# A change to a kernel

A Trainium2 kernel in Tile. Each change is traced through the code before it is run; then its result is given, and at the end why.

## The inputs

From the reference program:

~~~python
D_MODEL = 2048
BATCH = 1
SEQ = 256
DEPTH = 1
CHUNK = 64
HG_HEADS = 8
HG_DK = 128
HG_DV = 128
HG_WIDTH = HG_HEADS * HG_DV
AT_HEADS = 16
AT_DH = 64
AT_WIDTH = AT_HEADS * AT_DH
LEFT_CHUNKS = 8
BAND = (LEFT_CHUNKS + 1) * CHUNK
REL_CLIP = 256
N_REL = 2 * REL_CLIP + 1
D_FF = 4 * D_MODEL
N_BRANCH = 2
EPS = 1e-6
D_IN = 4 * HG_WIDTH + 3 * AT_WIDTH + N_BRANCH * D_MODEL
SPLIT_POINTS = (HG_WIDTH, 2 * HG_WIDTH, 3 * HG_WIDTH, 4 * HG_WIDTH,
                4 * HG_WIDTH + AT_WIDTH, 4 * HG_WIDTH + 2 * AT_WIDTH, 4 * HG_WIDTH + 3 * AT_WIDTH)
GRID_W = 64
GM_GROUPS = 8
GM_HEAD = 128
GM_WIDTH = GM_GROUPS * GM_HEAD
CHUNK_2 = 128
NA_HEADS = 16
NA_HEAD_DIM = 64
NA_WIDTH = NA_HEADS * NA_HEAD_DIM
NA_KR = 8
NA_KC = 16
IN_COLS = 2 * GM_WIDTH + 3 * NA_WIDTH + N_BRANCH * D_MODEL
D_FF_2 = 5504
CONV_W = 3
RMS_EPS = 1e-6
LN_EPS = 1e-5
NEG_INF = -1e30
_drawn_inputs = setup_inputs
def setup_inputs(seed=0):
    out = dict(first_inputs(seed))
    for name, value in second_inputs(seed + 1).items():
        if name != "x":
            out[name + "_2"] = value
    return out
def setup_inputs(seed=0):
    import zlib
    import numpy as np
    out = dict(_drawn_inputs(seed))
    spreads = {}
    factors = {'hg_norm_w': 6.794,
     'rel_bias': 5.947,
     'norm_mix_w': 4.459,
     'gm_ln_b_2': 8.0,
     'conv_b_2': 8.0,
     'norm_mlp_w': 8.0}
    for name, (base, spread) in spreads.items():
        noise = np.random.default_rng([zlib.crc32(name.encode()), seed]).standard_normal(out[name].shape)
        drawn = base * np.exp(spread * noise) if base else spread * noise
        out[name] = __import__('jax').numpy.asarray(drawn.astype(out[name].dtype))
    for name, factor in factors.items():
        out[name] = (out[name] * factor).astype(out[name].dtype)
    return out
~~~

## The kernel

This version passes the check below. Parts that the changes do not touch are left out, as marked.

~~~python
import numpy as np
from contextlib import ExitStack
import concourse.bass as bass
import concourse.tile as tile
from concourse import mybir
F32 = mybir.dt.float32
F32R = mybir.dt.float32r
U8 = mybir.dt.uint8
AF = mybir.ActivationFunctionType
ALU = mybir.AluOpType
AX = mybir.AxisListType
PSUM = bass.MemoryType.PSUM
P = 128
T = 256
D = 2048
KT = D // P
NFF1 = 8192 // P
NFF2 = 5504 // P
EPS = 1e-6
LN_EPS = 1e-5
NEG = -1e30
GATES_AHEAD = 2
WARM = 10
HALF = 1024
CHUNK = 8
FF2_CHUNKS = [8, 8, 8, 8, 7, 2, 2]
CV = {}
# ... lines 28 to 33 left out
CV_W = _at
class Half:
    def __init__(self, src, n, emit):
        self.src, self.n, self.emit = src, n, emit
class Builder:
    AHEAD = 3
    DMA_AHEAD = 6
    def __init__(self, ctx, tc, io):
        self.tc, self.nc, self.io = tc, tc.nc, io
        pool = lambda name, bufs, **k: ctx.enter_context(tc.tile_pool(name=name, bufs=bufs, **k))
# ... lines 44 to 60 left out
    def name(self, s):
        self.serial += 1
        return f"{s}_{self.serial}"
    def big(self, s, dt=F32, shape=(P, 8, T)):
        return self.big_p.tile(list(shape), dt, tag="big", name=self.name(s))
    def h4(self, s, shape):
        return self.h4_p.tile(list(shape), F32, tag="h4", name=self.name(s))
    def mid(self, s, shape=(P, 512)):
        return self.mid_p.tile(list(shape), F32, tag="mid", name=self.name(s))
    def t256(self, s):
        return self.t_p.tile([P, T], F32, tag="t", name=self.name(s))
    def col(self, s, n=2):
        return self.s_p.tile([P, n], F32, tag="s", name=self.name(s))
    def sm(self, s):
        return self.sm_p.tile([P, 512], F32, tag="sm", name=self.name(s))
    def cv(self, name, i=0):
        at, _ = CV[name]
        return self.cvec[:, at + i : at + i + 1]
    def parts(self, name, n):
        return [self.big_p.tile([P, 4, 2, T], F32R, tag="big", name=self.name(name)) for _ in range(n // 4)]
    def split(self, hi, lo, src, scale=None):
        nc = self.nc
        if scale is None:
            nc.scalar.activation(hi, src, AF.Copy)
            nc.vector.tensor_tensor(lo, src, hi.bitcast(F32), ALU.subtract)
        else:
            nc.scalar.activation(hi, src, AF.Copy, scale=scale)
            nc.vector.scalar_tensor_tensor(out=lo, in0=src, scalar=scale, in1=hi.bitcast(F32),
                                           op0=ALU.mult, op1=ALU.subtract)
    def split_x(self, tiles, m, src, scale=None, n=1):
        t, j = tiles[m // 4], m % 4
        if n == 1:
            self.split(t[:, j, 0, :], t[:, j, 1, :], src, scale)
        else:
            self.split(t[:, j : j + n, 0, :], t[:, j : j + n, 1, :], src, scale)
    def add(self, x):
        self.prog.append(x)
    def mm3(self, out, wh, wl, x, start, stop):
        nc = self.nc
        both = x.rearrange("p a t -> p (a t)")
        if stop:
            nc.tensor.matmul(out[:, :T], lhsT=wl, rhs=x[:, 0, :], start=False, stop=False)
            nc.tensor.matmul(out, lhsT=wh, rhs=both, start=start, stop=True)
        else:
            nc.tensor.matmul(out, lhsT=wh, rhs=both, start=start, stop=False)
            nc.tensor.matmul(out[:, :T], lhsT=wl, rhs=x[:, 0, :], start=False, stop=False)
    def unit_b(self, arr, u, x, evict, delay=1, small=False):
        box = {}
        def emit(i):
            def go(wh, wl):
                if i == 0:
                    box["ps"] = self.sm("mms") if small else self.mm_p.tile([P, 512], F32, tag="mm", name=self.name("mm"))
                ps = box["ps"]
                for j in range(8):
                    kt = 8 * i + j
                    w = slice(j * P, (j + 1) * P)
                    self.mm3(ps, wh[:, w], wl[:, w], x(kt), kt == 0, kt == 15)
                if i == 1:
                    self.later(delay, lambda: evict(ps))
            return go
        return [Half(arr[2 * u + i], HALF, emit(i)) for i in range(2)]
    def units(self, units, wave=0):
        for i in range(2):
            for u in units[:wave]:
                self.add(u[i])
        for u in units[wave:]:
            self.add(u[0])
            self.add(u[1])
    def group(self, srcs, n_k, x, evict, delay=1, small=False):
        box = {}
        def emit(i, n):
            def go(wh, wl):
                nc = self.nc
                if i == 0:
                    box["ps"] = [self.sm("mma") if small else self.mm_p.tile([P, 512], F32, tag="mm", name=self.name("mma"))
                                 for _ in range(2)]
                for j in range(n):
                    kt = 2 * i + j
                    xt = x(kt)
                    w = slice(j * 512, (j + 1) * 512)
                    for tt in range(2):
                        ps = box["ps"][tt]
                        ts = slice(tt * P, (tt + 1) * P)
                        nc.tensor.matmul(ps, lhsT=xt[:, 1, ts], rhs=wh[:, w], start=kt == 0, stop=False)
                        nc.tensor.matmul(ps, lhsT=xt[:, 0, ts], rhs=wh[:, w], start=False, stop=False)
                        nc.tensor.matmul(ps, lhsT=xt[:, 0, ts], rhs=wl[:, w], start=False, stop=kt == n_k - 1)
                if 2 * i + n == n_k:
                    self.later(delay, lambda: evict(box["ps"]))
            return go
        for i, src in enumerate(srcs):
            n = min(2, n_k - 2 * i)
            self.add(Half(src, n * 512, emit(i, n)))
    def to_features(self, z):
        out = []
        for half in range(2):
            ps = self.sm("tr")
            for j in range(2):
                for tt in range(2):
                    c = (2 * half + j) * P
                    self.nc.tensor.transpose(ps[:, j * T + tt * P : j * T + (tt + 1) * P], z[tt][:, c : c + P], self.ident)
            out.append(ps)
        return out
    def split_features(self, tiles, m, ps, scale=None):
        src = ps.rearrange("p (m t) -> p m t", m=2)
        if scale is not None:
            t = self.mid("sf")
            for j in range(2):
                self.nc.scalar.activation(t[:, j * T : (j + 1) * T], ps[:, j * T : (j + 1) * T], AF.Copy, scale=scale(m + j))
            src = t.rearrange("p (m t) -> p m t", m=2)
        self.split_x(tiles, m, src, n=2)
    def sum_squares(self, out, src):
        junk = self.mid("sq")
        self.nc.scalar.activation(junk, src, AF.Square, accum_out=out)
    def joined(self, ps, r=None):
        nc = self.nc
        t, z = self.t256("t"), self.t256("z")
        nc.scalar.activation(t, ps[:, T:], AF.Copy)
        nc.vector.tensor_tensor(z, ps[:, :T], t, ALU.add)
        if r is not None:
            nc.vector.tensor_tensor(z, z, r, ALU.mult)
        return z
    def later(self, ticks, fn):
        self.due.append((self.tick + ticks, fn))
    def start_bg(self, gen, period=1.0, phases=1):
        self.bgs.append([gen, period, -1.0, phases, False])
    def step_bg(self):
        for b in list(self.bgs):
            if b[2] >= 0 and b[2] // b[1] != (b[2] - 1) // b[1]:
                if next(b[0], self) is self:
                    self.bgs.remove(b)
                b[4] = b[3] == 2
            b[2] += 1
    def step_bg_second(self):
        for b in list(self.bgs):
            if b[4]:
                b[4] = False
                if next(b[0], self) is self:
                    self.bgs.remove(b)
    def drain_bg(self):
        while self.bgs:
            self.flush(self.tick + 1)
            for b in list(self.bgs):
                if next(b[0], self) is self:
                    self.bgs.remove(b)
    def flush(self, tick):
        self.active = [g for g in self.active if next(g, self) is not self]
        now = [fn for at, fn in self.due if at <= tick]
        self.due = [d for d in self.due if d[0] > tick]
        for fn in now:
            g = fn()
            if g is not None and next(g, self) is not self:
                self.active.append(g)
    def run(self):
        nc = self.nc
        halves = [x for x in self.prog if isinstance(x, Half)]
        raws, parts = {}, {}
        def dma(i, part=None):
            if i < len(halves):
                h = halves[i]
                if not part:
                    raws[i] = self.raw_p.tile([P, HALF], F32, tag="raw", name=self.name("raw"))
                s = slice(0, h.n) if part is None else slice(512 * part, 512 * part + 512)
                nc.sync.dma_start(raws[i][:, s], h.src[:, s])
        def prep(i, part=None):
            if i < len(halves):
                if not part:
                    wh = self.w_p.tile([P, HALF], F32R, tag="wh", name=self.name("wh"))
                    wl = self.w_p.tile([P, HALF], F32R, tag="wl", name=self.name("wl"))
                    parts[i] = (wh, wl)
                wh, wl = parts[i]
                s = slice(0, halves[i].n) if part is None else slice(512 * part, 512 * part + 512)
                self.split(wh[:, s], wl[:, s], raws[i][:, s])
                if part != 0:
                    raws.pop(i)
# ... lines 235 to 252 left out
    def square(self, src, scale=None):
        sq = self.t256("sq")
        self.nc.scalar.activation(sq, src, AF.Square, **({} if scale is None else {"scale": scale}))
        return sq
    def add_square(self, key, sq, first, engine=None):
        acc = self.st[key]
        if first:
            (engine or self.nc.gpsimd).tensor_copy(acc, sq)
        else:
            (engine or self.nc.gpsimd).tensor_tensor(acc, acc, sq, ALU.add)
    def new_acc(self, key):
        self.st[key] = self.r_p.tile([P, T], F32, tag="acc", name=self.name("acc"), bufs=2)
    def row(self, s):
        return self.r_p.tile([P, T], F32, tag="r", name=self.name(s))
    def over_features(self, acc):
        ps = self.sm("rs")
        self.nc.tensor.matmul(ps[:, :T], lhsT=self.ones, rhs=acc, start=True, stop=True)
        return ps
    def rsqrt_eps(self, out, src, scale, preload=True):
        if preload:
            self.nc.scalar.preload_act_table_set("natural_log_exp_and_others")
        self.nc.scalar.activation(out, src, AF.Ln, scale=scale, bias=self.eps)
        self.nc.scalar.activation(out, out, AF.Exp, scale=-0.5)
    def newton(self, y, x):
        nc = self.nc
        t = self.t256("nw")
        nc.vector.tensor_tensor(t, y, y, ALU.mult)
        nc.vector.scalar_tensor_tensor(out=t, in0=t, scalar=-0.5, in1=x, op0=ALU.mult, op1=ALU.mult)
        nc.vector.scalar_tensor_tensor(out=y, in0=t, scalar=1.5, in1=y, op0=ALU.add, op1=ALU.mult)
    def make_r(self, acc, preload=True):
        ps = self.over_features(acc)
        yield
        r, x = self.row("rstd"), self.t256("ms")
        self.rsqrt_eps(r, ps[:, :T], 1.0 / D, preload)
        self.nc.vector.tensor_scalar(x, ps[:, :T], 1.0 / D, EPS, ALU.mult, ALU.add)
        self.newton(r, x)
        self.st["R"] = r
    def rows_to_cols(self, r):
        nc = self.nc
        ps = self.sm("rc")
        for tt in range(2):
            nc.tensor.matmul(ps[:, tt : tt + 1], lhsT=r[0:1, tt * P : (tt + 1) * P], rhs=self.ones[0:1, 0:1],
                             start=True, stop=True)
        yield
        c = self.r_p.tile([P, 2], F32, tag="rc", name=self.name("rcol"), bufs=2)
        nc.vector.tensor_copy(c, ps[:, 0:2])
        self.st["rc"] = c
    def rsqrt_cols(self, y, x, preload=True):
        nc = self.nc
        self.rsqrt_eps(y, x, 1.0, preload)
        nc.vector.tensor_scalar(x, x, EPS, None, ALU.add)
        t = self.col("nw", x.shape[-1])
        nc.vector.tensor_tensor(t, y, y, ALU.mult)
        nc.vector.scalar_tensor_tensor(out=t, in0=t, scalar=-0.5, in1=x, op0=ALU.mult, op1=ALU.mult)
        nc.vector.scalar_tensor_tensor(out=y, in0=t, scalar=1.5, in1=y, op0=ALU.add, op1=ALU.mult)
    def mean_square(self, ss):
        x = self.col("ms")
        self.nc.vector.tensor_reduce(out=x, in_=ss, op=ALU.add, axis=AX.X)
        self.nc.vector.tensor_scalar(x, x, 1.0 / D, None, ALU.mult)
        return x
    def cols_to_row(self, c):
        nc = self.nc
        diag, ps = self.t256("diag"), self.sm("row")
        for tt in range(2):
            s = slice(tt * P, (tt + 1) * P)
            nc.vector.tensor_scalar(diag[:, s], self.ident, c[:, tt : tt + 1], None, ALU.mult)
        yield
        nc.tensor.matmul(ps[:, :T], lhsT=self.ones, rhs=diag, start=True, stop=True)
        yield
        r = self.row("R")
        nc.vector.tensor_copy(r, ps[:, :T])
        self.st["R"] = r
    def begin(self, dma, prep):
        nc, io, st = self.nc, self.io, self.st
        const = lambda name, shape, dt=F32: self.const.tile(shape, dt, name=name)
        self.cvec = const("cvec", [P, CV_W])
        self.ones = const("ones", [P, P])
        self.eps = const("eps", [P, 1])
        self.ident = const("ident", [P, P])
        self.masks = const("masks", [P, 6, P], U8)
# ... lines 333 to 338 left out
        part = lambda a, at, n: a[at // 8][:, at % 8 : at % 8 + n, :]
        def load(a, n, engine=nc.sync):
            engine.dma_start(part(x, a, n), io["xT"][:, a : a + n, :])
        def scaled(a, n):
            for kt in range(a, a + n):
                nc.scalar.activation(part(xg, kt, 1), part(x, kt, 1), AF.Copy, scale=self.cv("norm_mix_w", kt))
        def split_scaled(kt):
            hi, lo = (st["x"][kt // 4][:, kt % 4, i, :] for i in range(2))
            src, g = x[kt // 8][:, kt % 8, :], self.cv("norm_mix_w", kt)
            nc.vector.tensor_scalar(hi, src, g, None, ALU.mult)
            nc.vector.scalar_tensor_tensor(out=lo, in0=src, scalar=g, in1=hi.bitcast(F32), op0=ALU.mult, op1=ALU.subtract)
        def split(a, n):
            hi, lo = (st["x"][a // 4][:, a % 4 : a % 4 + n, i, :] for i in range(2))
            nc.vector.tensor_copy(hi, part(xg, a, n))
            nc.vector.tensor_tensor(lo, part(xg, a, n), hi.bitcast(F32), ALU.subtract)
# ... lines 354 to 384 left out
        sq = [self.big("xsq") for _ in range(2)]
        a = [part(sq, 4 * q, 4).rearrange("p k t -> p (k t)") for q in range(4)]
        def squares():
# ... lines 388 to 391 left out
            for q in range(4):
                nc.scalar.activation(part(sq, 4 * q, 4), part(x, 4 * q, 4), AF.Square)
                if q:
                    nc.vector.tensor_tensor(a[0], a[0], a[q], ALU.add)
# ... lines 396 to 400 left out
            yield
            nc.gpsimd.tensor_copy(self.masks, m)
            nc.gpsimd.memset(self.scan, 1.0)
            nc.gpsimd.memset(self.scan[:, 0:1], 0.0)
            nc.gpsimd.memset(self.scan[:, P : P + 1], 0.0)
        self.active.append(squares())
    def x_of(self, key):
        st = self.st
        return lambda kt: st[key][kt // 4][:, kt % 4]
    def ev(self, key, h, scale=None):
        nc, st = self.nc, self.st
        def go(ps):
            if h == 0:
                st[key] = self.big(key)
            out = st[key][:, h, :]
            t = self.t256("t")
            nc.scalar.activation(t, ps[:, T:], AF.Copy)
            nc.vector.tensor_tensor(t, ps[:, :T], t, ALU.add)
            if scale is None:
                nc.vector.tensor_tensor(out, t, st["R"], ALU.mult)
            else:
                nc.vector.scalar_tensor_tensor(out=out, in0=t, scalar=scale, in1=st["R"], op0=ALU.mult, op1=ALU.mult)
        return go
    def ev_a(self, key, n):
        nc, st = self.nc, self.st
        def go(ps):
            if n == 0:
                st[key] = self.big(key, shape=(P, 2, 1024))
            for tt in range(2):
                nc.vector.tensor_scalar(st[key][:, tt, n * 512 : (n + 1) * 512], ps[tt], st["rc"][:, tt : tt + 1], None, ALU.mult)
        return go
    def set(self, key):
        self.add(lambda: self.st.__setitem__(key, True))
    def first(self):
        nc, io, st = self.nc, self.io, self.st
        w = io["w_in"]
        x = self.x_of("x")
        def chain():
            yield from self.make_r(st.pop("acc"))
            yield
            yield from self.rows_to_cols(st["R"])
        b = lambda key, name, h, scale=None, delay=1: self.unit_b(w[key], h, x, self.ev(name, h, scale), delay)
        self.add(lambda: self.later(6, chain))
        self.units([self.unit_b(w["hf"], h, x, self.ev("zf", h), max(1, 3 - h), h in (4, 5)) for h in range(8)], wave=6)
        self.add(lambda: self.start_bg(self.hg_gate()))
        self.units([b("hq", "zq", h) for h in range(8)])
        self.add(lambda: self.start_bg(self.hg_scores(), 2))
        for n in range(2):
            self.group([w["hi"][8 * n + i] for i in range(8)], KT, x, self.ev_a("hv", n))
        self.units([b("hg", "zg", h) for h in range(8)])
        self.set("hg_in")
        self.units([b("aq", "aq", h, 0.125) for h in range(8)])
        self.units([b("ak", "ak", h) for h in range(8)])
        for n in range(2):
            self.group([w["av"][8 * n + i] for i in range(8)], KT, x, self.ev_a("av", n))
        self.add(lambda: self.start_bg(self.attention(P), 1.4, 2))
        self.merge(w["ga"], w["gb"], io["w_br"], x)
        self.out_proj(io["w_out"], io["xt"], "norm_mlp_w")
        self.ffn1()
    def hg_gate(self):
        nc, st = self.nc, self.st
        yield
        l0, l1 = self.cvec[:, CV["lb0"][0] : CV["lb0"][0] + 8], self.cvec[:, CV["lb1"][0] : CV["lb1"][0] + 8]
        mx, e0, e1 = self.col("mx", 8), self.col("e0", 8), self.col("e1", 8)
        lb = self.const.tile([P, 8], F32, name="lb")
        omlb = self.const.tile([P, 8], F32, name="omlb")
        nc.vector.tensor_tensor(mx, l0, l1, ALU.max)
        nc.vector.tensor_tensor(e0, l0, mx, ALU.subtract)
# ... lines 469 to 479 left out
        for h in range(8):
            nc.vector.tensor_scalar(zf[:, h, :], zf[:, h, :], omlb[:, h : h + 1], lb[:, h : h + 1], ALU.mult, ALU.add)
            if h == 3:
                yield
        kk = st["kk"] = self.big("kk")
        yield
        nc.vector.tensor_scalar(kk, zf, -1.0, 1.0, ALU.mult, ALU.add)
        nc.scalar.activation(zf, zf, AF.Ln)
        b = st["b"] = self.big("b")
        yield
        yield
# ... lines 491 to 494 left out
    def hg_scores(self):
        nc, st = self.nc, self.st
        yield
        zq = st.pop("zq")
        q = st["q"] = self.big("q")
        for i in range(2):
            nc.scalar.activation(q[:, 4 * i : 4 * i + 4, :], zq[:, 4 * i : 4 * i + 4, :], AF.Sigmoid)
        yield
        for i in range(2):
            s = slice(4 * i, 4 * i + 4)
            nc.vector.scalar_tensor_tensor(out=q[:, s, :].rearrange("p h t -> p (h t)"), in0=zq[:, s, :].rearrange("p h t -> p (h t)"),
                                           scalar=float(P) ** -0.5, in1=q[:, s, :].rearrange("p h t -> p (h t)"), op0=ALU.mult, op1=ALU.mult)
            yield
        kk, b = st["kk"], st["b"]
        sc0 = st["sc0"] = self.big("sc0")
        sc1 = st["sc1"] = self.big("sc1", shape=(P, 8, P))
        nc.gpsimd.memset(sc0[:, :, 0:P], 0.0)
        nc.gpsimd.memset(sc1, 0.0)
        def prepare(B, g):
            hs = slice(4 * g, 4 * g + 4)
# ... lines 515 to 527 left out
        def scale(pre):
            e, ev_, kv, qv = pre
            nc.vector.tensor_tensor(ev_[:, :, 0, :], ev_[:, :, 0, :], kv[:, :, 0, :], ALU.mult)
            nc.vector.tensor_tensor(ev_[:, :, 1, :], ev_[:, :, 1, :], qv[:, :, 1, :], ALU.mult)
        def products(B, g, e):
            if B == P:
                ps = self.sm("sc")
                for hh in range(4):
                    nc.tensor.matmul(ps[:, hh * P : (hh + 1) * P], lhsT=e[:, hh, 0:P], rhs=e[:, hh, P:T], start=True, stop=True)
                return [ps]
            out = []
            for tt in range(2):
                ps = self.sm("sc")
                ts = slice(tt * P, (tt + 1) * P)
                for hh in range(4):
                    if B >= 32:
                        for o in range(0, P, 2 * B):
                            at = tt * P + o
                            nc.tensor.matmul(ps[o : o + B, hh * P + o + B : hh * P + o + 2 * B], lhsT=e[:, hh, at : at + B],
                                             rhs=e[:, hh, at + B : at + 2 * B], start=True, stop=True)
                        continue
                    if B == 0:
                        lhs, rhs = kk[:, 4 * g + hh, ts], q[:, 4 * g + hh, ts]
                    else:
                        lhs = rhs = e[:, hh, ts]
                    nc.tensor.matmul(ps[:, hh * P : (hh + 1) * P], lhsT=lhs, rhs=rhs, start=True, stop=True)
                out.append(ps)
            return out
        def place(B, g, pss):
            hs = slice(4 * g, 4 * g + 4)
            v = [ps.rearrange("p (h t) -> p h t", h=4) for ps in pss]
            if B == P:
                nc.scalar.activation(sc0[:, hs, P:T], v[0], AF.Copy)
                return
            for tt in range(2):
                dst = (sc0[:, hs, 0:P], sc1[:, hs, :])[tt]
                if B >= 32:
                    for o in range(0, P, 2 * B):
                        nc.scalar.activation(dst[o : o + B, :, o + B : o + 2 * B], v[tt][o : o + B, :, o + B : o + 2 * B], AF.Copy)
                else:
                    li = {16: 0, 8: 1, 4: 2, 2: 3, 1: 4, 0: 5}[B]
                    mask = self.masks[:, li : li + 1, :].to_broadcast([P, 4, P])
                    nc.vector.copy_predicated(dst, mask, v[tt])
        jobs = [(B, g) for B in (128, 64, 32, 16, 8, 4, 2, 1, 0) for g in range(2)]
        pre, pss = {}, {}
        for i in range(len(jobs) + 3):
            if 0 <= i - 2 < len(jobs):
                B, g = jobs[i - 2]
                pss[i - 2] = products(B, g, pre[i - 2][0] if B else None)
            if 0 <= i - 1 < len(jobs) and jobs[i - 1][0]:
                scale(pre[i - 1])
            if 0 <= i - 2 < len(jobs):
                B, g = jobs[i - 2]
                place(B, g, pss.pop(i - 2))
                pre.pop(i - 2, None)
            if i < len(jobs) and jobs[i][0]:
                pre[i] = prepare(*jobs[i])
            yield
        for key in ("kk", "b", "q"):
            st.pop(key)
        while "hg_in" not in st:
            yield
        yield
        zg, hv = st.pop("zg"), st.pop("hv")
        sg = self.big("sg")
        nc.scalar.activation(sg, zg, AF.Sigmoid)
        o = self.big("o")
        sqs = {}
        for h in range(9):
            if h < 8:
                ps = self.sm("o")
                nc.tensor.matmul(ps[:, :T], lhsT=hv[:, 0, h * P : (h + 1) * P], rhs=sc0[:, h, :], start=True, stop=False)
                nc.tensor.matmul(ps[:, P:T], lhsT=hv[:, 1, h * P : (h + 1) * P], rhs=sc1[:, h, :], start=False, stop=True)
            if h > 0:
                ps2 = self.sm("ss")
                nc.tensor.matmul(ps2[:, :T], lhsT=self.ones, rhs=sqs.pop(h - 1), start=True, stop=True)
            if h < 8:
                sq = sqs[h] = self.t256("osq")
                nc.scalar.activation(sq, ps[:, :T], AF.Square)
                nc.vector.tensor_copy(o[:, h, :], ps[:, :T])
            if h > 0:
                r = self.t256("or")
                self.rsqrt_eps(r, ps2[:, :T], 1.0 / P, h == 1)
                nc.vector.scalar_tensor_tensor(out=o[:, h - 1, :], in0=o[:, h - 1, :], scalar=self.cv("hg_norm_w"), in1=r,
                                               op0=ALU.mult, op1=ALU.mult)
            yield
        st.pop("sc0"), st.pop("sc1")
        ya = st["ya"] = self.parts("ya", 8)
        for i in range(4):
            s = slice(2 * i, 2 * i + 2)
            nc.vector.tensor_tensor(sg[:, s, :], sg[:, s, :], zg[:, s, :], ALU.mult)
            yield
            nc.vector.tensor_tensor(o[:, s, :], o[:, s, :], sg[:, s, :], ALU.mult)
            self.split_x(ya, 2 * i, o[:, s, :], n=2)
            yield
    def attention(self, n0):
        nc, st = self.nc, self.st
        aq, ak, av, bias = st.pop("aq"), st.pop("ak"), st.pop("av"), self.io["bias1" if n0 == P else "bias2"]
        yb = st["yb"] = self.parts("yb", 8)
        W = n0 + T
        sl = (slice(0, n0), slice(n0, W))
        n1 = W - T
        blocks = ((0, 0), (1, 0), (1, 1)) if n0 == P else ((0, 0), (1, 0), (0, 1), (1, 1))
        biases, scores, probs, pts, out = {}, {}, {}, {}, {}
        def load(h):
            if h < 16:
                b = biases[h] = self.mid("bias")
                nc.sync.dma_start(b[:, :W], bias[h])
        n = lambda tt: sl[tt].stop - sl[tt].start
        load(0)
        load(1)
        yield
        yield
        for i in range(16 + 4):
            if i < 16 and i % 2 == 0:
                pss = [self.sm("s") for _ in range(2)]
                for tt in range(2):
                    for off, ps in zip((0, 64), pss):
                        nc.tensor.matmul(ps[:, sl[tt]], lhsT=aq[off : off + 64, i // 2, tt * P : (tt + 1) * P],
                                         rhs=ak[off : off + 64, i // 2, 0 : n(tt)], start=True, stop=True)
            if i < 16:
                ps = pss[i % 2]
            if 0 <= i - 2 < 16:
                p = probs.pop(i - 2)
                pst = self.sm("pt")
                for c, (tt, sb) in enumerate(blocks):
                    at = sl[tt].start + sb * P
                    nc.tensor.transpose(pst[:, c * P : (c + 1) * P], p[:, at : at + P], self.ident)
            two = [h for h in (i - 4, i - 3) if 0 <= h < 16] if i % 2 == 0 else []
            if two:
                po = self.sm("po")
                for kb, c in ((0, slice(0, T)), (1, slice(T - n1, T))):
                    for h in two:
                        off = 64 * (h % 2)
                        nc.tensor.matmul(po[off : off + 64, c], lhsT=av[:, kb, h * 64 : (h + 1) * 64],
                                         rhs=pts[h][:, (0, T)[kb] : (T, W)[kb]], start=kb == 0, stop=kb == 1)
            yield
            load(i + 2)
            if 0 <= i - 2 < 16:
                pt = pts[i - 2] = self.mid("pts")
                nc.scalar.activation(pt[:, :W], pst[:, :W], AF.Copy)
            if 0 <= i - 1 < 16:
                s, nm = scores.pop(i - 1)
                den = self.col("den")
                for tt in range(2):
                    nc.scalar.activation(s[:, sl[tt]], s[:, sl[tt]], AF.Exp, scale=-1.0, bias=nm[:, tt : tt + 1], accum_out=den[:, tt : tt + 1])
            if i < 16:
                b = biases.pop(i)
                t, nm2 = self.mid("sc"), self.col("nm")
                for tt in range(2):
                    nc.vector.tensor_tensor_reduce(out=t[:, sl[tt]], in0=ps[:, sl[tt]], in1=b[:, sl[tt]], op0=ALU.add, op1=ALU.min,
                                                   scale=-1.0, scalar=3.0e38, accum_out=nm2[:, tt : tt + 1])
                scores[i] = (t, nm2)
            if two:
                pts.pop(i - 4), pts.pop(i - 3)
                self.split_x(yb, (i - 4) // 2, po[:, :T])
            if 0 <= i - 1 < 16:
                nc.vector.reciprocal(den, den)
# ... lines 686 to 690 left out
        nc, st = self.nc, self.st
        g = {}
        def ev_raw(key, n):
            def go(ps):
                if n == 0:
                    st[key] = self.big(key, shape=(P, 2, 1024))
                for tt in range(2):
                    nc.scalar.activation(st[key][:, tt, n * 512 : (n + 1) * 512], ps[tt], AF.Copy, scale=st["rc"][:, tt : tt + 1])
            return go
        def ev_gate(key, n):
            def go(ps):
                g[key, n] = [self.mid("g") for _ in range(2)]
                for tt in range(2):
                    nc.scalar.activation(g[key, n][tt], ps[tt], AF.Sigmoid, scale=st["rc"][:, tt : tt + 1])
            return go
        def sigmoid(n):
            def go():
                for key in ("ga", "gb"):
                    z = st[key][:, :, n * 512 : (n + 1) * 512]
                    nc.scalar.activation(z, z, AF.Sigmoid)
                    g[key, n] = [z[:, tt, :] for tt in range(2)]
            return go
        def begin():
            self.drain_bg()
            st["m"] = self.parts("m", KT)
# ... lines 716 to 747 left out
        nc, st = self.nc, self.st
        def begin():
            for k in ("ga", "gb", "R", "rc", "x", "u"):
                st.pop(k, None)
            h = st["h"] = [self.big("h", shape=(P, D)) for _ in range(2)]
            for q in range(2):
                for tt in range(2):
                    nc.sync.dma_start(h[tt][:, q * 1024 : (q + 1) * 1024], resid[:, tt, q * 1024 : (q + 1) * 1024])
            st["u"] = self.parts("u", KT)
            st["ss"] = self.new_sums()
        def ev_out(n):
            def go(ps):
                s = slice(n * 512, (n + 1) * 512)
                h = [st["h"][tt][:, s] for tt in range(2)]
                for tt in range(2):
                    nc.vector.tensor_tensor(h[tt], ps[tt], h[tt], ALU.add)
                for tt in range(2):
                    self.sum_squares(st["ss"][:, tt, n : n + 1], h[tt])
                yield
                trs = self.to_features(h)
                yield
                for half in range(2):
                    self.split_features(st["u"], 4 * n + 2 * half, trs[half], lambda m: self.cv(gname, m))
# ... lines 771 to 774 left out
    def new_sums(self):
        return self.s_p.tile([P, 2, 4], F32, tag="ss", name=self.name("ss"), bufs=2)
    def new_r(self):
        x, y = self.mean_square(self.st.pop("ss")), self.col("rs")
        self.rsqrt_cols(y, x)
        yield
        yield from self.cols_to_row(y)
    def add_down(self, n, finish=None):
        nc, st = self.nc, self.st
        def go(ps):
            s = slice(n * 512, (n + 1) * 512)
            h = [st["h"][tt][:, s] for tt in range(2)]
            for tt in range(2):
                nc.vector.tensor_tensor(h[tt], ps[tt], h[tt], ALU.add)
            if finish is not None:
                yield from finish(n, h)
        return go
    def load_nf(self, name):
        def go():
            self.st["nf"] = self.big("nf", shape=(P, D))
            self.nc.sync.dma_start(self.st["nf"], self.io[name].partition_broadcast(P))
        return go
    def ffn1(self):
        nc, st, io = self.nc, self.st, self.io
        n_c = NFF1 // CHUNK
        acts = {}
        def ev_up(c, i):
            def go(ps):
                if i == 0:
                    acts[c] = self.parts("a", CHUNK)
                z = self.joined(ps, st["R"])
                a = self.t256("a")
                nc.vector.scalar_tensor_tensor(out=a, in0=z, scalar=0.0, in1=z, op0=ALU.max, op1=ALU.mult)
                yield
                self.split_x(acts[c], i, a)
            return go
        def up(c):
            self.units([self.unit_b(io["w_up"], c * CHUNK + i, self.x_of("u"), ev_up(c, i), 1 if c else max(1, 3 - i))
                        for i in range(CHUNK)], wave=0 if c else 4)
# ... lines 814 to 828 left out
        def down(c):
            if c == n_c - 1:
                self.add(self.load_nf("norm_final_w"))
            x = lambda kt: acts[c][kt // 4][:, kt % 4]
            for n in range(4):
                at = (4 * c + n) * (CHUNK // 2)
                self.group([io["w_down"][at + i] for i in range(CHUNK // 2)], CHUNK, x,
                           self.add_down(n, finish if c == n_c - 1 else None))
            self.add(lambda: acts.pop(c - 1, None))
        def begin():
            st.pop("m")
            self.later(3, self.new_r)
            self.g12 = self.const.tile([P, KT], F32, name="g12")
            a, b = CV["norm_final_w"][0], CV["norm_mix_2"][0]
            nc.vector.tensor_tensor(self.g12, self.cvec[:, a : a + KT], self.cvec[:, b : b + KT], ALU.mult)
# ... lines 844 to 851 left out
    def second(self):
        nc, io, st = self.nc, self.io, self.st
        w = io["w_in_2"]
        st2 = {}
        def chain():
# ... lines 857 to 860 left out
            xb, rb, c = self.mean_square(st.pop("ss2")), self.col("rb"), self.r_p.tile([P, 2], F32, tag="rc", name=self.name("rcol"), bufs=2)
# ... lines 862 to 875 left out
        def begin():
            st["x"] = st["u"]
            self.later(3, chain)
# ... lines 879 to 893 left out
    def ev_v(self, n):
        nc, st = self.nc, self.st
        def go(ps):
            if n == 0:
                st["gv"] = self.big("gv", shape=(P, 2, 1024))
            for tt in range(2):
                nc.scalar.activation(st["gv"][:, tt, n * 512 : (n + 1) * 512], ps[tt], AF.Gelu_apprx_tanh, scale=st["rc"][:, tt : tt + 1])
        return go
    def gmlp(self):
        nc, st, io = self.nc, self.st, self.io
# ... lines 904 to 910 left out
        stats = self.s_p.tile([P, 2, 2, 6], F32, tag="bn", name="bn", bufs=1)
        mv = self.s_p.tile([P, 2, 2], F32, tag="mv", name="mv", bufs=1)
        yield
        for tt in range(2):
# ... lines 915 to 922 left out
        for tt in range(2):
# ... lines 924 to 930 left out
        ya = st["ya"] = self.parts("ya", 8)
# ... lines 932 to 950 left out
    def ffn2(self):
        nc, st, io = self.nc, self.st, self.io
# ... lines 953 to 979 left out
        def up(c):
            us = []
            for i in range(sizes[c]):
                for part in range(2):
                    us.append(self.unit_b(io["w_up_2"], 2 * (starts[c] + i) + part, self.x_of("u"), ev_up(c, i, part),
                                          1 if c else max(1, 3 - len(us))))
            self.units(us, wave=0 if c else 4)
        kept = {}
        def ending(n, x):
            def products(tt, nn):
                ps = (self.sm("mms") if tt else self.mm_p.tile([P, 512], F32, tag="mm", name=self.name("mme")))
                wh, wl = kept[nn]
                for kt in range(2):
                    w, ts = slice(kt * 512, kt * 512 + 512), slice(tt * P, (tt + 1) * P)
                    nc.tensor.matmul(ps, lhsT=x(kt)[:, 1, ts], rhs=wh[:, w], start=kt == 0, stop=False)
                    nc.tensor.matmul(ps, lhsT=x(kt)[:, 0, ts], rhs=wh[:, w], start=False, stop=False)
                    nc.tensor.matmul(ps, lhsT=x(kt)[:, 0, ts], rhs=wl[:, w], start=False, stop=kt == 1)
                self.later(0, lambda: finish(tt, nn, ps))
            def go(wh, wl):
                kept[n] = (wh, wl)
                products(0, n)
                if n == 3:
                    for nn in range(4):
                        products(1, nn)
            return go
        def finish(tt, n, ps):
# ... lines 1006 to 1017 left out
            nc.vector.tensor_reduce(out=x, in_=st["ss"][:, tt, :], op=ALU.add, axis=AX.X)
# ... lines 1019 to 1021 left out
            for half, engine in ((2, nc.sync), (0, nc.scalar), (3, nc.sync), (1, nc.sync)):
                c = slice(512 * half, 512 * half + 512)
                if half < 2:
                    nc.scalar.activation(z[:, c], z[:, c], AF.Copy, scale=r)
                else:
                    nc.vector.scalar_tensor_tensor(out=z[:, c], in0=z[:, c], scalar=r, in1=st["nf"][:, c], op0=ALU.mult, op1=ALU.mult)
                engine.dma_start(io["out"][:, tt, c], z[:, c])
        def down(c):
            if c == n_c - 1:
                self.add(self.load_nf("norm_final_2"))
            n_k = sizes[c]
            x = lambda kt: acts[c][kt // 4][:, kt % 4]
            for n in range(4):
                pairs = n_k // 2
                at = 4 * sum(k // 2 for k in sizes[:c]) + n * pairs
                srcs = [io["w_down_2"][at + i] for i in range(pairs)]
                if n_k % 2:
                    srcs.append(io["w_down_2_odd"][n])
                if c < n_c - 1:
                    self.group(srcs, n_k, x, self.add_down(n), small=bool(n % 2))
                else:
                    self.add(Half(srcs[0], HALF, ending(n, x)))
            self.add(lambda: acts.pop(c - 1, None))
        def begin():
            st.pop("m")
            self.later(3, self.new_r)
# ... lines 1048 to 1053 left out
    def build(self):
        self.st = {}
        with self.tc.manual_schedule():
            self.x1 = self.tc.dram_tile([P, 2, D], F32, name="x1_dram")
            self.first()
            self.second()
            self.run()
def _b16(w):
    k, n = w.shape
    return np.ascontiguousarray(w.reshape(2, 8, P, n // P, P).transpose(3, 0, 2, 1, 4)).reshape(2 * (n // P), P, HALF)
def _a(w):
    k, n = w.shape
    a = w.reshape(k // 256, 2, P, n // 512, 512).transpose(3, 0, 2, 1, 4)
    return np.ascontiguousarray(a).reshape(-1, P, HALF)
def _branch(wa, wb):
    a = np.stack([_a(w).reshape(4, 4, P, HALF) for w in (wa, wb)], axis=1)
    return np.ascontiguousarray(a).reshape(32, P, HALF)
def _down(w, sizes):
    out, k = [], 0
    for n in sizes:
        out.append(_a(w[k * P : (k + n - n % 2) * P]))
        k += n
    return np.ascontiguousarray(np.concatenate(out))
def _cols(v):
    return np.ascontiguousarray(np.asarray(v).reshape(-1, P).T)
def _layout(i):
    f = lambda n: np.asarray(i[n])
    a = {}
    a["xT"] = np.ascontiguousarray(f("x")[0].T.reshape(KT, P, T).transpose(1, 0, 2))
    a["xt"] = np.ascontiguousarray(f("x")[0].reshape(2, P, D).transpose(1, 0, 2))
    a["norm_final_w"], a["norm_final_2"] = np.ascontiguousarray(f("norm_final_w")), np.ascontiguousarray(f("norm_final_2"))
    w = f("w_in")[0]
    c = lambda k: w[:, k * 1024 : (k + 1) * 1024]
    a["w_in.hq"], a["w_in.hf"], a["w_in.hi"], a["w_in.hg"] = _b16(c(0)), _b16(c(1)), _a(c(2)), _b16(c(3))
    a["w_in.aq"], a["w_in.ak"], a["w_in.av"] = _b16(c(4)), _b16(c(5)), _a(c(6))
    a["w_in.ga"], a["w_in.gb"] = _a(w[:, 7168:9216]), _a(w[:, 9216:11264])
    a["w_br"] = _branch(f("w_branch_a")[0], f("w_branch_b")[0])
    a["w_out"] = _a(f("w_out")[0])
    a["w_up"] = _b16(f("w_up")[0])
    a["w_down"] = _down(f("w_down")[0], [CHUNK] * (NFF1 // CHUNK))
    w = f("w_in_2")[0]
    a["w_in_2.u"], a["w_in_2.v"] = _b16(c(0)), _a(c(1))
    a["w_in_2.q"], a["w_in_2.k"], a["w_in_2.av"] = _b16(c(2)), _b16(c(3)), _a(c(4))
    a["w_in_2.ga"], a["w_in_2.gb"] = _a(w[:, 5120:7168]), _a(w[:, 7168:9216])
    wb = f("w_branch_2")[0]
    a["w_br_2"] = _branch(wb[:1024], wb[1024:])
    a["w_out_2"] = _a(f("w_out_2")[0])
    w = f("w_up_2")[0]
    w = w.reshape(D, 2, NFF2, P).transpose(0, 2, 1, 3).reshape(D, 2 * NFF2 * P)
    a["w_up_2"] = _b16(w)
    w = f("w_down_2")[0]
    a["w_down_2"] = _down(w, FF2_CHUNKS)
    odd = np.cumsum(FF2_CHUNKS)[[n % 2 for n in FF2_CHUNKS].index(1)] * P
    a["w_down_2_odd"] = np.ascontiguousarray(w[odd - P : odd].reshape(P, 4, 512).transpose(1, 0, 2))
    lb = f("lb_logits")
    parts = {
        "norm_mix_w": _cols(f("norm_mix_w")[0]), "norm_mlp_w": _cols(f("norm_mlp_w")[0]), "norm_final_w": _cols(f("norm_final_w")),
        "hg_norm_w": _cols(f("hg_norm_w")[0]), "lb0": _cols(lb[0]), "lb1": _cols(lb[1]),
        "norm_mix_2": _cols(f("norm_mix_2")[0]), "norm_ffn_2": _cols(f("norm_ffn_2")[0]),
        "conv_k_2": _cols(f("conv_k_2")[0]), "conv_b_2": _cols(f("conv_b_2")[0]),
    }
    a["cvec"] = np.ascontiguousarray(np.concatenate([parts[n] for n in CV], axis=1))
    rb = f("rel_bias")[0]
    t = np.arange(T)
    idx = np.clip(t[:, None] - t[None, :], -256, 256) + 256
    seen = (t[None, :] // 64) <= (t[:, None] // 64)
    full = np.where(seen[None], rb[:, idx], np.float32(NEG))
    a["bias1"] = np.ascontiguousarray(np.concatenate([full[:, :P, :P], full[:, P:, :]], axis=2))
    rpb = f("na_rpb_2")[0]
    row, col = t // 64, t % 64
    start = np.clip(col - 8, 0, 48)
    inw = (col[None, :] >= start[:, None]) & (col[None, :] < start[:, None] + 16)
    dr = row[None, :] - row[:, None] + 7
    dc = np.clip(col[None, :] - col[:, None], -15, 15) + 15
    full = np.where(inw[None], rpb[:, dr, dc], np.float32(NEG))
    a["bias2"] = np.ascontiguousarray(np.concatenate([full[:, :P, :], full[:, P:, :]], axis=2))
    a["ln_g"], a["ln_b"] = np.ascontiguousarray(f("gm_ln_g_2")[0]), np.ascontiguousarray(f("gm_ln_b_2")[0])
    a["w_s"] = np.ascontiguousarray(f("gm_w_s_2")[0].transpose(2, 0, 1))
    a["b_s"] = np.ascontiguousarray(f("gm_b_s_2")[0].reshape(-1))
    a["ident"] = np.eye(P, dtype=np.float32)
    s = np.arange(P)
    ms = []
    for b in (16, 8, 4, 2, 1):
        same = (s[:, None] // (2 * b)) == (s[None, :] // (2 * b))
        ms.append(same & ((s[:, None] // b) % 2 == 0) & ((s[None, :] // b) % 2 == 1))
    ms.append(s[:, None] == s[None, :])
    a["masks"] = np.ascontiguousarray(np.stack(ms, axis=1).astype(np.float32))
    return a
def kernel(**inputs):
    import concourse.bacc as bacc
    from concourse.bass_utils import run_bass_kernel_spmd
    arrays = {f"in_{k.replace('.', '_')}": v for k, v in _layout(inputs).items()}
    nc = bacc.Bacc("TRN2", target_bir_lowering=False, num_devices=1)
    io = {}
    for k in _LAYOUT_KEYS:
        a = arrays[f"in_{k.replace('.', '_')}"]
        ap = nc.dram_tensor(f"in_{k.replace('.', '_')}", a.shape, mybir.dt.from_np(a.dtype), kind="ExternalInput").ap()
        base, _, sub = k.partition(".")
        if sub:
            io.setdefault(base, {})[sub] = ap
        else:
            io[base] = ap
    io["out"] = nc.dram_tensor("out", (P, 2, D), F32, kind="ExternalOutput").ap()
    with tile.TileContext(nc) as tc, ExitStack() as ctx:
        Builder(ctx, tc, io).build()
    r = run_bass_kernel_spmd(nc, [arrays], core_ids=[0])
    out = r.results[0]["out"]
    return np.ascontiguousarray(out.transpose(1, 0, 2)).reshape(1, T, D)
_LAYOUT_KEYS = [
    "xT", "xt", "norm_final_w", "norm_final_2", "w_in.hq", "w_in.hf", "w_in.hi", "w_in.hg", "w_in.aq", "w_in.ak", "w_in.av", "w_in.ga", "w_in.gb", "w_br", "w_out",
    "w_up", "w_down", "w_in_2.u", "w_in_2.v", "w_in_2.q", "w_in_2.k", "w_in_2.av", "w_in_2.ga", "w_in_2.gb", "w_br_2",
    "w_out_2", "w_up_2", "w_down_2", "w_down_2_odd", "cvec", "bias1", "bias2", "ln_g", "ln_b", "w_s", "b_s", "ident", "masks",
]
~~~

## The check

Each version is built for the chip and then run in the instruction-level simulator with its race detector on. The run must end, and the outputs must be finite and agree with the reference within bounds. A version can fail by a data race, a semaphore race, a deadlock, NaN or inf, wrong values, a read of memory that it has not written, or a refusal by the build. The simulator fills memory that was never written with NaN and refuses most reads of bytes that still belong to an earlier tile. Tile gives a tile its slot at its first write; tiles of one tag take their slots in the order in which the code first writes them, while other ready work may be reordered; a deadlock over slots is found when the kernel is built. The race detector takes semaphore waits and drains, with what follows from them, as order. Queue order serves between TensorE's matmuls and transposes, except in the row-tile case below; on another engine it does not order a compute instruction's write after an earlier compute instruction's read, whatever the distance. It also counts as data races, when nothing orders them, two engines on one PSUM bank and 32-partition quadrant, reads included; two matmuls from different row tiles of one tiling mode into one bank and quadrant; and two Pool instructions in which different Q7 cores both read or both write the same 16 partitions, the cores being counted from each operand's start partition. A wait on an engine's compute instruction covers its earlier compute instructions. Most reads of SBUF or PSUM bytes last written under another tensor's name are refused, padding included.

## Change 1, to the kernel above

~~~diff
--- before.py
+++ after.py
@@ -447,7 +447,8 @@
         self.add(lambda: self.start_bg(self.hg_scores(), 2))
         for n in range(2):
             self.group([w["hi"][8 * n + i] for i in range(8)], KT, x, self.ev_a("hv", n))
-        self.units([b("hg", "zg", h) for h in range(8)])
+        for n in range(2):
+            self.group([w["hg"][8 * n + i] for i in range(8)], KT, x, self.ev_a("zg", n))
         self.set("hg_in")
         self.units([b("aq", "aq", h, 0.125) for h in range(8)])
         self.units([b("ak", "ak", h) for h in range(8)])
@@ -589,37 +590,45 @@
             yield
         yield
         zg, hv = st.pop("zg"), st.pop("hv")
-        sg = self.big("sg")
+        wb = self.t256("wb")
+        nc.sync.dma_start(wb[:, :P], self.io["hg_w"].partition_broadcast(P))
+        sg = self.big("sg", shape=(P, 2, 1024))
         nc.scalar.activation(sg, zg, AF.Sigmoid)
-        o = self.big("o")
-        sqs = {}
-        for h in range(9):
-            if h < 8:
+        yield
+        for tt in range(2):
+            nc.vector.tensor_tensor(sg[:, tt, :], sg[:, tt, :], zg[:, tt, :], ALU.mult)
+            yield
+            v = sg[:, tt, :].rearrange("p (h d) -> p h d", h=8)
+            nc.vector.tensor_tensor(v, v, wb[:, :P].rearrange("p (h d) -> p h d", h=1).to_broadcast([P, 8, P]), ALU.mult)
+            yield
+        ya = st["ya"] = self.parts("ya", 8)
+        by_head = lambda a: a.rearrange("p (h d) -> p h d", h=4)
+        for g in range(2):
+            z = []
+            for tt in range(2):
                 ps = self.sm("o")
-                nc.tensor.matmul(ps[:, :T], lhsT=hv[:, 0, h * P : (h + 1) * P], rhs=sc0[:, h, :], start=True, stop=False)
-                nc.tensor.matmul(ps[:, P:T], lhsT=hv[:, 1, h * P : (h + 1) * P], rhs=sc1[:, h, :], start=False, stop=True)
-            if h > 0:
-                ps2 = self.sm("ss")
-                nc.tensor.matmul(ps2[:, :T], lhsT=self.ones, rhs=sqs.pop(h - 1), start=True, stop=True)
-            if h < 8:
-                sq = sqs[h] = self.t256("osq")
-                nc.scalar.activation(sq, ps[:, :T], AF.Square)
-                nc.vector.tensor_copy(o[:, h, :], ps[:, :T])
-            if h > 0:
-                r = self.t256("or")
-                self.rsqrt_eps(r, ps2[:, :T], 1.0 / P, h == 1)
-                nc.vector.scalar_tensor_tensor(out=o[:, h - 1, :], in0=o[:, h - 1, :], scalar=self.cv("hg_norm_w"), in1=r,
-                                               op0=ALU.mult, op1=ALU.mult)
-            yield
+                for hh in range(4):
+                    h = 4 * g + hh
+                    c, d = slice(hh * P, (hh + 1) * P), slice(h * P, (h + 1) * P)
+                    nc.tensor.matmul(ps[:, c], lhsT=sc0[:, h, tt * P : (tt + 1) * P], rhs=hv[:, 0, d], start=True, stop=tt == 0)
+                    if tt:
+                        nc.tensor.matmul(ps[:, c], lhsT=sc1[:, h, :], rhs=hv[:, 1, d], start=False, stop=True)
+                yield
+                sq, ss, r = self.mid("osq"), self.col("oss", 4), self.col("or", 4)
+                nc.scalar.activation(sq, ps, AF.Square)
+                nc.vector.tensor_reduce(out=ss, in_=by_head(sq), op=ALU.add, axis=AX.X)
+                self.rsqrt_eps(r, ss, 1.0 / P, True)
+                o = self.mid("o")
+                nc.vector.tensor_tensor(o, ps, sg[:, tt, g * 512 : (g + 1) * 512], ALU.mult)
+                yield
+                nc.vector.tensor_tensor(by_head(o), by_head(o), r.rearrange("p (h d) -> p h d", d=1).to_broadcast([P, 4, P]), ALU.mult)
+                z.append(o)
+            yield
+            trs = self.to_features(z)
+            yield
+            for half in range(2):
+                self.split_features(ya, 4 * g + 2 * half, trs[half])
         st.pop("sc0"), st.pop("sc1")
-        ya = st["ya"] = self.parts("ya", 8)
-        for i in range(4):
-            s = slice(2 * i, 2 * i + 2)
-            nc.vector.tensor_tensor(sg[:, s, :], sg[:, s, :], zg[:, s, :], ALU.mult)
-            yield
-            nc.vector.tensor_tensor(o[:, s, :], o[:, s, :], sg[:, s, :], ALU.mult)
-            self.split_x(ya, 2 * i, o[:, s, :], n=2)
-            yield
     def attention(self, n0):
         nc, st = self.nc, self.st
         aq, ak, av, bias = st.pop("aq"), st.pop("ak"), st.pop("av"), self.io["bias1" if n0 == P else "bias2"]
@@ -1084,7 +1093,7 @@
     a["norm_final_w"], a["norm_final_2"] = np.ascontiguousarray(f("norm_final_w")), np.ascontiguousarray(f("norm_final_2"))
     w = f("w_in")[0]
     c = lambda k: w[:, k * 1024 : (k + 1) * 1024]
-    a["w_in.hq"], a["w_in.hf"], a["w_in.hi"], a["w_in.hg"] = _b16(c(0)), _b16(c(1)), _a(c(2)), _b16(c(3))
+    a["w_in.hq"], a["w_in.hf"], a["w_in.hi"], a["w_in.hg"] = _b16(c(0)), _b16(c(1)), _a(c(2)), _a(c(3))
     a["w_in.aq"], a["w_in.ak"], a["w_in.av"] = _b16(c(4)), _b16(c(5)), _a(c(6))
     a["w_in.ga"], a["w_in.gb"] = _a(w[:, 7168:9216]), _a(w[:, 9216:11264])
     a["w_br"] = _branch(f("w_branch_a")[0], f("w_branch_b")[0])
@@ -1127,6 +1136,7 @@
     dc = np.clip(col[None, :] - col[:, None], -15, 15) + 15
     full = np.where(inw[None], rpb[:, dr, dc], np.float32(NEG))
     a["bias2"] = np.ascontiguousarray(np.concatenate([full[:, :P, :], full[:, P:, :]], axis=2))
+    a["hg_w"] = np.ascontiguousarray(f("hg_norm_w")[0])
     a["ln_g"], a["ln_b"] = np.ascontiguousarray(f("gm_ln_g_2")[0]), np.ascontiguousarray(f("gm_ln_b_2")[0])
     a["w_s"] = np.ascontiguousarray(f("gm_w_s_2")[0].transpose(2, 0, 1))
     a["b_s"] = np.ascontiguousarray(f("gm_b_s_2")[0].reshape(-1))
@@ -1162,5 +1172,5 @@
 _LAYOUT_KEYS = [
     "xT", "xt", "norm_final_w", "norm_final_2", "w_in.hq", "w_in.hf", "w_in.hi", "w_in.hg", "w_in.aq", "w_in.ak", "w_in.av", "w_in.ga", "w_in.gb", "w_br", "w_out",
     "w_up", "w_down", "w_in_2.u", "w_in_2.v", "w_in_2.q", "w_in_2.k", "w_in_2.av", "w_in_2.ga", "w_in_2.gb", "w_br_2",
-    "w_out_2", "w_up_2", "w_down_2", "w_down_2_odd", "cvec", "bias1", "bias2", "ln_g", "ln_b", "w_s", "b_s", "ident", "masks",
+    "w_out_2", "w_up_2", "w_down_2", "w_down_2_odd", "cvec", "bias1", "bias2", "hg_w", "ln_g", "ln_b", "w_s", "b_s", "ident", "masks",
 ]
~~~

### Trace

1. Hunks in order.
 - `first`: zg changes from eight `unit_b` units to two `group` calls with `ev_a("zg", n)`: tag "mm", a "big" tile (P,2,1024), `st["rc"]` in place of `st["R"]`.
 - `hg_scores` tail: new `wb` (tag "t", DMA on sync), sg (P,2,1024), sm tiles "o" (tokens on partitions), mids "osq" and "o", cols of 4, `to_features`, `split_features` into ya. The old o tile, the ones-matmul for sums and the old gating loop go.
 - `_layout`: `w_in.hg` packed by `_a`; new array `hg_w`.
 - `_LAYOUT_KEYS`: "hg_w" added.

2. Weight indices. c(3) is 2048 x 1024, so `_a` gives (2, 8, 128, 2, 512), reshaped to 16 rows of [128, 1024]. `w["hg"][8 * n + i]` reads rows 0..7 and 8..15. In `group`, n_k = 16 and each half carries kt = 2i, 2i+1: first 0,1, middle 6,7, last 14,15, where stop is set. `_b16` also gave 16 rows, so the count of halves stays 16. Closed by `return np.ascontiguousarray(a).reshape(-1, P, HALF)`.

3. Is rc ready for zg? `ev_a` multiplies by `st["rc"][:, tt : tt + 1]`, one value per token partition. The hv groups run before zg and read the same column, produced by `rows_to_cols(st["R"])`. R is per token in the old form too, so the scale is the same. n = 0 creates zg, n = 1 fills columns 512..1023; "hg_in" is set after the halves, and the last eviction is deferred by one tick. Counting ticks from the first hv half, the generator starts with period 2: next number k comes at tick 1+2k. Nexts 0..3 precede the loop, whose 21 trips (18 jobs + 3) take nexts 4..24; next 25 (tick 51) pops kk, next 26 (tick 53) reads zg. zg's last half is tick 31. Written in time.

4. wb. `hg_norm_w` was used as a single column for every head, so [0] holds 128 values; `partition_broadcast(P)` into `wb[:, :P]` fills [128,128]. Only `wb[:, :P]` is read, so the unwritten half of the tile is never touched. The key "hg_w" has no dot, so `io["hg_w"]` exists. The broadcast view [P,1,P] to [P,8,P] is a legal free-dim zero step. wb lives through next 30, about ten ticks, while `ev` takes one "t" tile per unit; one held slot of the tag, with the old code having held osq and or there. The count in `__init__` is left out.

5. Products. g=0, tt=0: for hh 0..3, `lhsT=sc0[:, h, 0:128]` is [key, query], `rhs=hv[:, 0, d]` is [key, dim]; output [query, dim] in columns hh*128. tt=1: sc0[:, h, 128:256] with hv tile 0, then sc1 with hv tile 1. Last: g=1, hh=3, h=7, d = 896..1023. Do the starts in one bank harm each other? A start clears the bits of the whole bank. As the Trainium skill says in its PSUM page, only bits go, not data, and a group open at that moment would lose its sum. Here hh=0 is finished by `start=False, stop=True` before hh=1 starts. No group is open at a clear.

6. Reads of ps. ScalarE squares ps; VectorE multiplies ps by sg (one PSUM input). Same bank, two engines: a dependency tracked on one tensor orders them. sq is [P,512], `by_head(sq)` is [P,4,128], reduced over X to ss [P,4]. r = exp(-0.5 ln(ss/128 + eps)), the old formula per token and head. r [P,4] viewed [P,4,1], broadcast to [P,4,128], multiplies o in place elementwise. The preload repeated each time only changes the set loaded.

7. Value algebra: o * sigmoid(zg) * zg * w * r; w depends on dim within the head, and wb carries it on the free axis. Identical to the old product. `to_features(z)` puts block (2*half+j) at columns j*256 + tt*128, and `split_features(ya, 4*g + 2*half, ...)` takes m = 0,2 then 4,6, so m equals the head and m%4 is 0 or 2, fitting n=2. The consumer's ya layout is unchanged.

8. Big slots. Counting tiles in code order: at tick 53, x 4, sc0, sc1, zg, hv, sg, aq and ak: 11. The old loop held x 4, sc0, sc1, zg, hv, sg, o, aq, ak = 12. No rise in the peak.

9. sm slots are the tight place. The wave of 6 units with h in (4,5) small suggests four mm banks, leaving at most four sm of the eight. Old PSUM use in this generator ended about tick 69; new use runs to tick 87. Attention starts at half 80 with period 1.4 and two phases: steps at ticks 81, 83, 84, 86, 87. Its i=0 falls on tick 83, i=1 on 84, i=2 on 86. The generator holds "o" across ticks 79 to 81 and two "tr" tiles from next 42 (tick 85) to next 43 (tick 87). At tick 86 attention asks for two pss and one pst: 2 + 3 = 5, if four exist.

10. Does that fifth request close a cycle? pst's transpose waits on PE for a slot. ScalarE holds at `pt` behind pst, and the split of trs lies behind that on ScalarE. But pss[0] at i=2 is released by VectorE's `tensor_tensor_reduce` reading `ps[:, sl[tt]]`, which needs the score matmuls (issued before pst) and a bias; the `reciprocal` that depends on ScalarE comes after it. So pss[0] frees on VectorE alone and pst can take its bank. No cycle, provided slots are settled in engine order; part of `run` is left out, so the exact tick alignment is not certain.

11. Mid slots. z holds two o tiles plus osq; attention at that time holds about two biases, two scores and little else, short of its steady seven. Closed by attention being at its first trips. The cols "oss" and "or" are short-lived, and tag "s" already holds width 8.

12. Weighing. Shapes, values, bank flags and first writes all close. The riskiest access is pst's first write at attention i=2 beside the two held "tr" banks; the line that closes it is `nc.vector.tensor_tensor_reduce(out=t[:, sl[tt]], in0=ps[:, sl[tt]]`, which frees a bank without ScalarE. The forecast is a pass, with a slot deadlock as the main remaining danger.

Verdict before the run: it passes the check (chance of passing: 70 in 100).

### Result

The version deadlocked.

~~~text
DeadlockException: Deadlock detected!
Tile pt_572_3297 (needed by I-3298, InstMatmult from kernel.py::664) is waiting for a slot of tag 'sm' of pool 'sm' (bufs=4); all of that tag's slots are held by s_570_3291, s_571_3292, tr_565_3263, tr_566_3268.
If the tiles on a line above must be live at the same time, raise bufs= for their tag or give some of them another tag.
  line 1167, in kernel: with tile.TileContext(nc) as tc, ExitStack() as ctx:
~~~

## Trying a fix

Tag `sm` has 4 slots. `s_570` and `s_571` are attention's `pss`, `tr_565` and `tr_566` are the two tiles of `trs = self.to_features(z)` in `hg_scores`, and the transpose at `kernel.py::664` needs a fifth for `pst`. The added `yield` after `to_features` lets attention run before `split_features` reads the banks, and attention's own reader of `pss[0]` is also emitted after `pst`, behind its `yield`. Under `manual_schedule` no release precedes the request, contrary to step 10. A repair must let no `sm` tile of this tail outlive its step. Lowering attention's need would not do: at even i from 4 it takes `pss`, `pst` and `po`, all four. The `yield` after the `o` matmuls is the same slip, so it goes too.

~~~diff
--- before.py
+++ after.py
@@ -614,5 +614,4 @@
                     if tt:
                         nc.tensor.matmul(ps[:, c], lhsT=sc1[:, h, :], rhs=hv[:, 1, d], start=False, stop=True)
-                yield
                 sq, ss, r = self.mid("osq"), self.col("oss", 4), self.col("or", 4)
                 nc.scalar.activation(sq, ps, AF.Square)
@@ -626,5 +625,4 @@
             yield
             trs = self.to_features(z)
-            yield
             for half in range(2):
                 self.split_features(ya, 4 * g + 2 * half, trs[half])
~~~

Every `o` and `tr` bank is now read in the step that fills it, so none is held when attention asks for four. By the trace's count the tail ends at next 37, tick 75, before attention starts. `ya[0]` is first written at next 34, when `zg` is dead, and `ya[1]` at next 37, after the last reads of `hv`, `sg` and the scores, so the `big` peak does not rise. A fault hidden behind the deadlock, in the left-out lines or the race check, is the remaining risk. Chance of passing: 85 in 100.

The patched version passed the check.

The pass confirms that the deadlock is gone; no chip ran the patched version, and neither removed `yield` was tested alone. It cures the fault for the check, giving up two interleaving points and the overlap with attention. "A repair must let no `sm` tile of this tail outlive its step" is too strong: ending before attention starts suffices. "at even i from 4" ends at 14; no `pss` follows. "Lowering attention's need would not do" is not borne out either: by the same count `i = 4` falls on tick 88, after the `tr` banks are last read at tick 87, so one bank fewer at `i = 2` would have been enough for this collision. That was not tried.

## Why change 1 failed

A tile's slot cannot come free to a first write for which the tile's own reader waits; the message bears this out, since it lists `s_570` as held: its reader first writes `t`, a `mid` tile, and tiles of one tag are first written in code order, so it comes after `pt`, whose copy reads the blocked `pst`. The old tail was safe twice over: its loop read both `ps` and `ps2` before each `yield`, and its last PSUM reads fell at about tick 69, before attention began.

On a chip. The build stops while the instructions are being ordered, so no program exists and nothing reaches a chip.

The trace in hindsight. Step 10 went wrong. Step 9 had the collision, "At tick 86 attention asks for two pss and one pst: 2 + 3 = 5", but step 10 closed it with "pss[0] frees on VectorE alone and pst can take its bank". That takes engine order for slot order, a condition that step 10 named and did not check against the first writes of the `mid` tiles `pt` and `t`. Step 12 repeats the error by naming that reader as the closing line. The next and tick counts in steps 3, 8 and 9 recount correctly. In the patched version, by the same count, the tail ends at tick 75 and no such overlap is left. The count takes one call of `step_bg` per half, and the loop of `run` that would show this is left out; the tiles in the message agree with it.

To carry over. When a change makes a background generator hold tiles of a shared PSUM tag until later under `manual_schedule()`, count the tag's live tiles in code order at each tick where it meets the next generator. Do not count a slot as freed by a reader that the code writes after the waiting tile's first write, unless nothing (such as data, its engine's order, the tag order of the tiles that it writes or a slot that it needs itself) makes it wait for that tile.
